# A change to a kernel

A Trainium2 kernel in raw Bass. Each change is traced through the code before it is run; then its result is given, and at the end why.

## The inputs

From the reference program:

~~~python
D_MODEL = 2048
BATCH = 1
SEQ = 256
DEPTH = 1
HEAD_DIM = 128
GRID_W = 64
Q_BLOCK = 128
EPS = 1e-6
A_HEADS = D_MODEL // (2 * HEAD_DIM)
A_KV_HEADS = A_HEADS // 4
A_GROUP = A_HEADS // A_KV_HEADS
A_ROPE_THETA = 10000.0
AXIAL_DIM = HEAD_DIM // 2
B_VDIM = 2 * HEAD_DIM
B_HEADS = D_MODEL // (2 * B_VDIM)
PARTIAL_ROPE_DIM = HEAD_DIM // 4
PARTIAL_ROPE_THETA = 500000.0
A_Q = A_HEADS * HEAD_DIM
A_KV = A_KV_HEADS * HEAD_DIM
B_QK = B_HEADS * 2 * HEAD_DIM
B_V = B_HEADS * B_VDIM
D_IN = A_Q + 2 * A_KV + 2 * B_QK + B_V
D_MIX = A_Q + B_V
D_FF = 5632
DEPTH_2 = 2
CTX_LEN = 256
POOL_WIDTH = D_MODEL // 4
CONV_WIDTH = D_MODEL // 4
NA_WIDTH = D_MODEL - POOL_WIDTH - CONV_WIDTH
MIX_WIDTH = POOL_WIDTH + NA_WIDTH + CONV_WIDTH
POOL_WINDOWS = (2, 4, 8, 16)
POOL_GROUP = POOL_WIDTH // len(POOL_WINDOWS)
NA_HEAD_DIM = 64
NA_HEADS = NA_WIDTH // NA_HEAD_DIM
NA_KH = 8
NA_KW = 16
ROPE_THETA = 10000.0
CONV_K = 31
NORM_EPS = 1e-6
LN_EPS = 1e-5
OFF_A_V = 0
def setup_inputs(seed=0):
    out = dict(first_inputs(seed))
    for name, value in second_inputs(seed + 1).items():
        if name != "x":
            out[name + "_2"] = value
    return out
def setup_inputs(seed=0):
    import zlib
    import numpy as np
    out = dict(_drawn_inputs(seed))
    spreads = {}
    factors = {'ffn1_norm': 5.081,
     'mix_norm': 3.025,
     'a_q_norm': 8.0,
     'a_k_norm': 8.0,
     'b_q_norm': 4.934,
     'b_k_norm': 4.578,
     'b_subln': 5.887,
     'ffn2_norm': 8.0,
     'out_norm': 2.875,
     'ctx_2': 2.794,
     'b_mod_2': 8.0,
     'norm_g_2': 8.0,
     'pool_scale_2': 4.243,
     'na_rpb_2': 24.703,
     'conv_dw_b_2': 57.762,
     'conv_ln_g_2': 42.021,
     'conv_ln_b_2': 64.0,
     'conv_pw_b_2': 60.247,
     'final_norm_g_2': 21.201}
    for name, (base, spread) in spreads.items():
        noise = np.random.default_rng([zlib.crc32(name.encode()), seed]).standard_normal(out[name].shape)
        drawn = base * np.exp(spread * noise) if base else spread * noise
        out[name] = __import__('jax').numpy.asarray(drawn.astype(out[name].dtype))
    for name, factor in factors.items():
        out[name] = (out[name] * factor).astype(out[name].dtype)
    return out
~~~

## The kernel

This version passes the check below. Parts that the changes do not touch are left out, as marked.

~~~python
from contextlib import ExitStack
import numpy as np
import concourse.bass as bass
from concourse import mybir
F32 = mybir.dt.float32
F32R = mybir.dt.float32r
ACT = mybir.ActivationFunctionType
ALU = mybir.AluOpType
AX = mybir.AxisListType.X
P = 128
D = 2048
KT = D // P
L = 256
CH = 512
# ... lines 15 to 18 left out
HD = 128
# ... lines 20 to 22 left out
NA_H, NA_D = 16, 64
GRID = 64
RPB_R, RPB_C = 15, 31
# ... lines 26 to 34 left out
def rope_tables():
    t = np.arange(L, dtype=np.float32)
    rows, cols = np.floor(t / GRID).astype(np.float32), (t % GRID).astype(np.float32)
# ... lines 38 to 41 left out
    def pair(dim):
        r, c = table(rows, dim, 10000.0), table(cols, dim, 10000.0)
        return [np.concatenate([r[k], c[k]], 1) for k in range(2)]
    a = pair(64)
    b = table(t, 32, 500000.0)
    n = [np.tile(m, (1, 2)) for m in pair(32)]
# ... lines 48 to 56 left out
def bias_rows(rpb):
    q, k = np.arange(GRID)[:, None], np.arange(GRID)[None, :]
    first = np.clip(q - 8, 0, GRID - 16)
    cols = np.clip(k - q + RPB_C // 2, 0, RPB_C - 1)
    rows = np.arange(6)[None, :] + 5 - np.arange(2)[:, None]
    b = rpb[:, :, rows[:, None, :, None], cols[None, :, None, :]]
# ... lines 63 to 67 left out
def build(nc, a, out, xs_dram):
    ctx = ExitStack()
    with ctx:
        sem_names = """raw0 raw1 raw2 raw3 hi_made lo_made pieces_used acc_done acc_taken tp_done tg_full tg_hi
            tg_lo ss_made var_made sd_made const_in rows_in cols_made cols_taken gate_act dve_step
# ... lines 73 to 79 stand in the diff
        base = (nc.sbuf_base + 63) // 64 * 64
        top = [base]
        def at(name, offset, shape, dt=F32):
            top[0] = max(top[0], base + offset + 4 * int(np.prod(shape[1:])))
            return nc.alloc_sbuf_tensor_at(name, shape, dt, offset=base + offset)
        K1 = 1024
# ... lines 86 to 88 left out
        H = 32 * K1
        Q = 96 * K1
        h1 = [at("h1_hi", H, [P, KT, L], F32R), at("h1_lo", H + 16 * K1, [P, KT, L], F32R)]
        x1 = at("x1", H + 48 * K1, [P, 2, D])
        zst = at("zst", H, [P, KT, 2 * L])
# ... lines 94 to 97 left out
        oT_hi = at("oT_hi", H + 32 * K1, [P, KT, L], F32R)
        oT_lo = [at(f"oT_lo{k}", Q + (20 + 8 * k) * K1, [P, KT // 2, L], F32R) for k in range(2)]
        cb = [at("cb0", Q + 96 * K1, [P, 2, KH]), at("cb1", H + 40 * K1, [P, 2, KH])]
        mw = at("mw", H + 32 * K1, [P, 2, KH])
# ... lines 102 to 118 left out
        hT = [at("hT_hi", H, [P, KT, 2 * L], F32R), at("hT_lo", H + 32 * K1, [P, KT, 2 * L], F32R)]
# ... lines 120 to 124 left out
        qkvg = at("qkvg", Q, [P, 4, 4, 2 * CH])
# ... lines 126 to 131 left out
        fgain = at("fgain", Q + 64 * K1, [P, D])
        yT = at("yT", Q + 64 * K1, [P, 4, 2, YW])
        cv = at("cv", Q + 73 * K1, [P, 4, 2 * L])
        ya = at("ya", Q + 83 * K1, [P, 4, CH])
# ... lines 136 to 142 stand in the diff
        rn = at("rn", H + 18 * K1, [P, 2, 2, P])
        zb = at("zb", H + 31 * K1, [P, 2, CH])
        sT = at("sT", H + 35 * K1, [P, 2, CH])
        cpw = at("cpw", H + 23 * K1, [P, 4, CH])
        cpb = at("cpb", H + 21 * K1, [P, CH])
        ball = at("ball", H + 39 * K1, [P, NA_H * 6 * GRID + L])
        bias = ball[:, 0:NA_H * 6 * GRID].rearrange("p (h n) -> p h n", n=6 * GRID)
        nil = ball[:, NA_H * 6 * GRID:]
# ... lines 151 to 188 left out
        acc = [ctx.enter_context(nc.psum_tensor(f"acc{i}", [P, CH], F32)) for i in range(4)]
        tp = [ctx.enter_context(nc.psum_tensor(f"tp{i}", [P, CH], F32)) for i in range(2)]
        cgw = ctx.enter_context(nc.psum_tensor("cgw", [P, 2, CH], F32))
        cg = [cgw[:, i, :] for i in range(2)]
# ... lines 193 to 216 left out
        for ly in range(2):
# ... lines 218 to 257 left out
        def wait(eng, name, value):
            if not isinstance(value, int) or value > 0:
                eng.wait_ge(S[name], value)
# ... lines 261 to 282 left out
        def hi_piece(act, g):
# ... lines 284 to 286 left out
            wait(act, "pieces_used", g + 1 - RING)
            act.activation(hi[:, g % RING, :], raw_piece(g), ACT.Copy).then_inc(S["hi_made"], 1)
# ... lines 289 to 298 left out
        def chunk_pieces(pe, src, nt, p0, kts, bank, free, after=None, before=None):
# ... lines 300 to 319 left out
        def bank_done(eng, ph, nt, c, t, kts=16):
# ... lines 321 to 338 left out
        def pair_cols(lap, u, off, width):
            first = lap * P + (u * P + off)
            return slice(first, first + width)
# ... lines 342 to 367 left out
        def _(sp):
            def unit(g, src):
                wait(sp, "lo_made", 4 * ((g - RING) // 2) + g % 2 + 3 if g >= RING else 0)
                sp.dma_start(raw[:, g % RING, :].rearrange("p (j n) -> p j n", j=2), src).then_inc(S[f"raw{g % RING}"], 16)
            def mod_load(n):
                wait(sp, "mod_done", n - 1)
                ly, m = divmod(n, MODS)
                cols = slice(m // 2 * P, (m // 2 + 1) * P)
# ... lines 376 to 414 left out
            for ly in range(2):
# ... lines 416 to 418 left out
                wait(sp, "acc_taken", phases[f"ca{ly}"].taken)
# ... lines 420 to 429 left out
                sp.dma_start(cpw[:], a["conv_pw_2"][ly].rearrange("(k p) n -> p k n", p=P)).then_inc(S["cf_in"], 16)
                sp.dma_start(cpb[:], row_bc(a["conv_pw_b_2"][ly:ly + 1, :], CH)).then_inc(S["cf_in"], 16)
# ... lines 432 to 444 left out
        def _(act):
# ... lines 446 to 474 left out
            def square(junk, src, dst):
                wait(act, "sq_made", squares[0])
# ... lines 477 to 503 left out
            def gate_up(ph, ly, extra):
                def u_hi(c, f):
                    act.wait_ge(S["tp_done"], ph.groups + 2 * c + f + 1)
                    act.activation(uT[0][:, 4 * c + 2 * f:4 * c + 2 * f + 2, :], tp[f][:].rearrange("p (k n) -> p k n", n=L),
                                   ACT.Copy).then_inc(S["tg_hi"], 1)
                for c in range(FC):
# ... lines 510 to 515 left out
                    wait(act, "tp_done", ph.groups + 2 * c)
                    for t in range(2):
                        gate_done(act, ph, c, 0, t)
                        act.activation(ub[:, t], acc[t][:], ACT.Silu, scale=rs[:, t:t + 1]).then_inc(S["gate_act"], 1)
# ... lines 520 to 558 left out
            def exps(q):
                act.wait_ge(S["m_ready"], q + 1)
                if 2 <= q < 10:
                    act.wait_ge(S["cg_done"], q - 1)
                elif q >= 12:
                    act.wait_ge(S["cg_done"], 9 + (q - 12) // 2)
# ... lines 565 to 571 left out
            def pt_copy(k):
                act.wait_ge(S["cg_done"], k + 1)
                if k >= 2:
                    act.wait_ge(S["o_done"], k - 1)
                act.activation(pt1[:, k % 2], tp[0][:].rearrange("p (k n) -> p k n", n=L),
                               ACT.Copy).then_inc(S["cg_taken"], 1)
            def head_hi(q):
                act.wait_ge(S["o_done"], q + 1)
                act.activation(oT_hi[:, q, :], tp[1][:, 0:L], ACT.Copy).then_inc(S["oh_hi"], 1)
            head_squares = [0]
            def head_square(pos, t, h):
                n = head_squares[0]
                wait(act, "hq_made", n - 7)
# ... lines 585 to 588 left out
            def at1_side(s):
# ... lines 590 to 604 left out
                for g in now(T_AT, s - 5):
                    act.wait_ge(S["tq_done"], g + 1)
                    c0 = TG[g][2]
                    act.activation(qkT[:, c0:c0 + 2, :], cg[TG[g][3]][:].rearrange("p (k n) -> p k n", n=L),
                                   ACT.Copy).then_inc(S["tq_taken"], 1)
# ... lines 610 to 620 left out
                for h in now((155, 156, 166, 167), s):
                    act.wait_ge(S["tp_done"], g0 + h + 1)
                    act.activation(oT_hi[:, 8 + 2 * h:10 + 2 * h, :], cg[h % 2][:].rearrange("p (k n) -> p k n", n=L),
                                   ACT.Copy).then_inc(S["tg_hi"], 1)
# ... lines 625 to 689 left out
            def ca0_side(c, j):
# ... lines 691 to 694 left out
                if j in (5, 7):
                    t = (5, 7).index(j)
                    act.wait_ge(S["rs_made"], 5)
                    act.activation(x4[:, t], x1[:, t], ACT.Copy, scale=zs[:, t:t + 1]).then_inc(S["x4_in"], 1)
# ... lines 699 to 713 left out
            cgs = 12
            for ly in range(2):
                nt = NT[ly]
                z_side = (ca0_side, ca1_side)[ly]
                def ca_side(c, j, ly=ly, nt=nt, z_side=z_side):
# ... lines 719 to 727 left out
                    if c == 3 and j in (2, 3, 8, 9):
# ... lines 729 to 732 left out
                        act.activation(yT[:, k, 0:nt // 2, PAD:PAD + L],
                                       tp[k % 2][:, 0:nt * P].rearrange("p (s n) -> p s n", n=L),
                                       ACT.Copy).then_inc(S["yt_taken"], 1)
                    if c == 3 and j in (11, 12, 15, 16):
                        g = (11, 12, 15, 16).index(j)
                        act.wait_ge(S["pl_done"], 4 * ly + g + 1)
                        act.activation(pdT[:, g, 0:nt * P], cg[g % 2][:, 0:nt * P], ACT.Copy).then_inc(S["pl_taken"], 1)
# ... lines 740 to 743 left out
                    if c == 0 and 5 <= j < 5 + nt:
                        act.wait_ge(S["acc_taken"], phases[f"ca{ly}"].taken + 5 * nt)
                        act.activation(gC[:, j - 5], ca[:, 2, j - 5], ACT.Silu).then_inc(S["gc_made"], 1)
                for k, (nm_, _, n_, _) in enumerate(SEGS[ly]):
# ... lines 748 to 763 stand in the diff
                    k = (4 if ly else 0) + t
                    act.wait_ge(S["cz_done"], k + 1)
                    if t >= 2:
                        act.wait_ge(S["pw_done"], k - 1)
                    for c in range(4):
                        ins = act.activation(sT[:, t % 2, c * P:(c + 1) * P], cg[t % 2][:, c * P:(c + 1) * P], ACT.Silu,
# ... lines 770 to 778 stand in the diff
                        act.activation(pr[:, u % 2], pr[:, u % 2], ACT.Exp, bias=nm[:, u % 2, 0:1], scale=-1.0,
                                       accum_out=sm[:, u % 2, 0:1]).then_inc(S["p_made"], 1)
                    else:
                        for t in range(2):
                            ins = act.activation(pr[:, u % 2, t * L:(t + 1) * L], acc[u % 2][:, t * L:(t + 1) * L],
# ... lines 784 to 786 left out
                def na_pt(lap, u):
                    act.wait_ge(S["pt_done"], lap * U + (u0 + u + 1))
                    act.wait_ge(S["o_done"], lap * U + (12 + max(u0 + u - 1, 0)))
# ... lines 790 to 803 stand in the diff
                na_laps(act, step, nt)
                units += 8 * U
                cgs += 16
                def o_hi(n, ly=ly, nt=nt):
                    ph = phases[f"mx{ly}"]
                    act.wait_ge(S["tp_done"], ph.turns + n + 1)
                    act.activation(hT[0][:, kt_of(n), 0:nt * P], o_bank(nt, n), ACT.Copy).then_inc(S["tg_hi"], 1)
                def o2_side(c, j, ly=ly, nt=nt):
                    if c == 0 and j < 16:
                        o_hi(j)
                    for i in gate_at(nt, c, j - 6):
                        who, k = strip_of(nt, i)
                        act.wait_ge(S["gs_done"], 8 * ly + i + 1)
                        act.activation(gatb[:, who, k * CH:(k + 1) * CH], cg[i % 2][:], ACT.Copy).then_inc(S["gs_taken"], 1)
# ... lines 818 to 840 left out
            act.activation(x4[:, 0], x4[:, 0], ACT.Copy, scale=zs[:, 0:1]).then_inc(S["y_made"], 1)
# ... lines 842 to 845 left out
        def _(dve):
            link = Link(dve, S["dve_step"])
# ... lines 848 to 852 left out
            def sum_squares(nt):
# ... lines 854 to 857 left out
                dve.tensor_scalar(rs[:, 0:nt], ss[:, 0:nt], 1.0 / D, EPS, ALU.mult, ALU.add).then_inc(S["var_made"], 1)
# ... lines 859 to 870 left out
            def modulation(ly, c):
# ... lines 872 to 878 left out
                dve.scalar_tensor_tensor(out=mA[:, c], in0=mA[:, c], scalar=1.0, in1=vec[:, (3 + ly) * KT:(4 + ly) * KT],
                                         op0=ALU.add, op1=ALU.mult).then_inc(S["mods_made"], 1)
# ... lines 881 to 888 left out
            def z_diag(a, n):
                dve.wait_ge(S["rs_made"], norms[0])
                dve.tensor_tensor(sdg[:, 0:n], ident[:].unsqueeze(1).broadcast_to([P, n, P]),
                                  zs[:, a:a + n].unsqueeze(2).broadcast_to([P, n, P]), ALU.mult).then_inc(S["s_diag"], 1)
            def z_full(ph, src, n, streams):
                f0 = ph.fulls + later(streams)
                wait(dve, "tg_lo", ph.groups - ph.fulls + f0 + n - 1)
                cols = slice(streams[0] * L, (streams[-1] + 1) * L)
                dve.tensor_tensor(tm2[:, n % 2, cols], src[:, kt_of(n), cols], cg[0][:, cols], ALU.mult)\
                   .then_inc(S["tg_full"], 1)
            def z_lo(ph, n, streams):
                kt = kt_of(n)
                dve.wait_ge(S["tg_hi"], ph.groups + later(streams) + n + 1)
                for who in streams:
                    cols = slice(who * L, (who + 1) * L)
# ... lines 904 to 907 left out
            def mod_part(n):
# ... lines 909 to 911 left out
                wait(dve, "mod_done", n)
# ... lines 913 to 918 left out
            def gate_up(ph, gates, ly, extra):
                def u_lo(c, f):
                    cols = slice(4 * c + 2 * f, 4 * c + 2 * f + 2)
# ... lines 922 to 939 left out
            def down_proj(ph, ly, after):
                for c in range(4):
# ... lines 942 to 947 left out
                    for t in range(2):
                        bank_done(dve, ph, 2, c, t, DK)
                        xv = x1[:, t, c * CH:(c + 1) * CH]
                        dve.scalar_tensor_tensor(out=xv, in0=acc[2 * (c % 2) + t][:], scalar=0.5, in1=xv, op0=ALU.mult,
                                                 op1=ALU.add).then_inc(S["acc_taken"], 1)
# ... lines 953 to 967 left out
            dve.tensor_copy(vec[:], acc[0][:, 0:NV]).then_inc(S["cols_taken"], 1)
# ... lines 969 to 1010 left out
            def axial_tables(k):
                g = gbc[:, k].rearrange("p (b s n) -> p b s n", b=2, s=2)
                dve.tensor_tensor(tA[:, k, 0], ropa[:, 0], both_tiles(gbc[:, k], HD), ALU.mult)
                for t in range(2):
                    dst, sn = (v.rearrange("p (b s n) -> p b s n", b=2, s=2) for v in (tA[:, k, 1, t], ropa[:, 1, t]))
# ... lines 1016 to 1027 left out
            def swapped(pos, t):
                nh, k, x = 4 if pos else 2, int(pos in (0, 3, 5)), qk_src(pos, t)
                for hf in range(2):
                    if pos < 3:
                        xv, rv = (v.rearrange("p (h b s n) -> p h b s n", b=2, s=2, n=32) for v in (x, rp2[:, 0:nh * HD]))
                        sn = tA[:, k, 1, t].rearrange("p (b s n) -> p b s n", b=2, s=2)[:, :, hf, :]
                        ins = dve.tensor_tensor(rv[:, :, :, hf, :], xv[:, :, :, 1 - hf, :],
                                                sn.unsqueeze(1).broadcast_to([P, nh, 2, 32]), ALU.mult)
                    else:
                        d0, d1 = 16 * hf, 16 * (1 - hf)
                        xv, rv = x.rearrange("p (h n) -> p h n", n=HD), rp2[:, 0:nh * 32].rearrange("p (h n) -> p h n", n=32)
# ... lines 1039 to 1041 left out
            def rotated(pos, t):
                nh, k, x = 4 if pos else 2, int(pos in (0, 3, 5)), qk_src(pos, t)
                xv = x.rearrange("p (h n) -> p h n", n=HD)
# ... lines 1045 to 1053 left out
            def k_scaled(pos, t):
                nh, c0 = (2, 0) if pos == 0 else (4, 4 * pos - 2)
                xv = qk_src(pos, t).rearrange("p (h n) -> p h n", n=HD)
# ... lines 1057 to 1179 left out
            def x_add(c, t):
                xv = x1[:, t, c * CH:(c + 1) * CH]
                dve.tensor_tensor(xv, acc[2 * (c % 2) + t][:], xv, ALU.add).then_inc(S["acc_taken"], 1)
# ... lines 1183 to 1205 left out
            def d2_side(c, j):
# ... lines 1207 to 1213 left out
                if c == 3 and j == 32:
                    z_sums(4, 6, 4)
                    dve.tensor_scalar(zv[:, 4:6], zv[:, 4:6], 1.0 / D, EPS, ALU.mult, ALU.add).then_inc(S["var_made"], 1)
# ... lines 1217 to 1225 left out
            dve.scalar_tensor_tensor(out=zv[:, 2:4], in0=zv[:, 0:2], scalar=EPS, in1=zv[:, 2:4], op0=ALU.mult,
                                     op1=ALU.add).then_inc(S["var_made"], 1)
# ... lines 1228 to 1264 left out
            for ly in range(2):
                nt = NT[ly]
                def ca_take(i, t, ly=ly):
                    if i == 0 and t == 0:
                        dve.wait_ge(S["xs_out"], 16 * (ly + 1))
                    dve.tensor_copy(ca[:, CA[i][1], t], acc[t][:]).then_inc(S["acc_taken"], 1)
                z_side = (ca0_side, ca1_side)[ly]
                def ca_side(c, j, ly=ly, nt=nt, z_side=z_side):
# ... lines 1273 to 1277 left out
                    if c == 3 and j in (4, 5, 6, 7):
                        k = 4 * ly + j - 4
                        dve.tensor_scalar(cv[:, j - 4], ones[:, 0:1].broadcast_to([P, 2 * L]), cvec[:, k:k + 1], None,
                                          ALU.mult).then_inc(S["conv_step"], 1)
                    if c == 4 and j in (9, 10, 14, 15)[:nt]:
# ... lines 1283 to 1287 left out
                        link(dve.tensor_tensor(ya[:, t], cg[t % 2][:], psc[:], ALU.mult))
# ... lines 1289 to 1292 left out
                for nm_, c0, n_, snt in SEGS[ly]:
                    def tap(i, s, c0=c0):
                        j = i + c0
                        dve.wait_ge(S["conv_step"], j * 16 + (132 * ly + s + 1))
                        c, kk = s % 4, s // 4
                        yv = yT[:, c, 0:ns_, bass.ds(j * 4 + kk, L)]
                        av = cv[:, c, 0:nt * P].rearrange("p (s n) -> p s n", n=L)
                        dve.scalar_tensor_tensor(out=av, in0=yv, scalar=dw[:, ly, bass.ds(j * 16 + s, 1)], in1=av,
                                                 op0=ALU.mult, op1=ALU.add).then_inc(S["conv_step"], 1)
                    def take4(i, t, c0=c0):
                        dve.tensor_copy(qkvg[:, c0 // 2, t, bass.ds(i * CH, CH)], acc[t][:]).then_inc(S["acc_taken"], 1)
                    stream(phases[f"s{ly}{nm_}"], n_, snt, take4, extra=tap)
                for t in range(nt):
                    dve.wait_ge(S["cf_done"], (4 if ly else 0) + t + 1)
                    link(dve.bn_stats(bn[:, t], acc[t][:]))
                for t in range(nt):
                    ins = dve.bn_aggr(mv[:, t], bn[:, t])
                link(ins)
                dve.tensor_scalar(sv[:, 0:nt], mv[:, 0:nt, 1], LN_EPS, None, ALU.add).then_inc(S["z_made"], 1)
                dve.wait_ge(S["cf_sd"], ly + 1)
                link(dve.reciprocal(sv[:, 0:nt], sv[:, 0:nt]))
                U = 6 if nt == 4 else 4
                u0, kinds = units, kinds_of(nt)
# ... lines 1316 to 1338 stand in the diff
                        e, t = kinds[u % U]
                        if u % U == 0:
                            dve.wait_ge(S["bias_in"], 64 * (ly + 1))
                            dve.wait_ge(S["nil_made"], ly + 1)
# ... lines 1343 to 1345 left out
                        dve.tensor_tensor_reduce(pr[:, u % 2].rearrange("p (s n) -> p s n", n=L),
                                                 acc[u % 2][:].rearrange("p (s n) -> p s n", n=L), both, -1.0, 3e38, ALU.add,
                                                 ALU.min, nm[:, u % 2, 0:1]).then_inc(S["m_ready"], 1)
                    else:
                        link(dve.tensor_reduce(mx[:, u % 2], acc[u % 2][:].rearrange("p (t n) -> p t n", n=L), AX,
                                               ALU.max))
                        dve.tensor_scalar(nm[:, u % 2], mx[:, u % 2], -1.0, None, ALU.mult).then_inc(S["m_ready"], 1)
                def na_sum(lap, u):
                    dve.wait_ge(S["p_made"], lap * U + (16 + u0 + u + 1))
                    dve.wait_ge(S["o_taken"], lap * U + (ot0 + u - 1))
                    link(dve.reciprocal(rr[:, u % 2], sm[:, u % 2]) if kinds[u % U][1] == 2 else
                         dve.reciprocal(rr[:, u % 2, 0:1], sm[:, u % 2, 0:1]))
                def na_out(lap, u):
                    e, t = kinds[u % U]
                    dve.wait_ge(S["o_done"], lap * U + (12 + u0 + u + 1))
                    for k, tt in enumerate((2, 3) if t == 2 else (t,)):
                        gv = qkvg[:, 3, tt, pair_cols(lap, u // U, e * NA_D, NA_D)]
                        ins = dve.scalar_tensor_tensor(out=gv, in0=acc[2 + u % 2][:, k * NA_D:(k + 1) * NA_D],
                                                       scalar=rr[:, u % 2, k:k + 1], in1=gv, op0=ALU.mult, op1=ALU.mult)
# ... lines 1365 to 1387 stand in the diff
                        cols = slice(k * L, (k + 1) * L)
                        ins = dve.tensor_tensor(r2[k], tp[t % 2][:, cols], cpb[:, cols], ALU.add)
                    link(ins)
                    for k in range(2):
                        cols = slice(k * L, (k + 1) * L)
                        ins = dve.tensor_tensor(gC[:, t, cols], r2[k], gC[:, t, cols], ALU.mult)
                    ins.then_inc(S["yc_made"], 1)
                for t in range(nt):
                    if t >= 2:
                        dve.wait_ge(S["cz_done"], (4 if ly else 0) + t - 1)
                    dve.tensor_scalar(zb[:, t % 2], acc[t][:], mv[:, t, 0:1], sv[:, t:t + 1], ALU.subtract,
# ... lines 1399 to 1410 stand in the diff
                na_max(0, 0)
                na_max(0, 1)
                na_laps(dve, step, nt)
                units += 8 * U
                def o_low(n, ly=ly, nt=nt):
                    dve.wait_ge(S["tg_hi"], phases[f"mx{ly}"].groups + n + 1)
                    cols = slice(0, nt * P)
                    dve.tensor_tensor(hT[1][:, kt_of(n), cols], o_bank(nt, n), hT[0][:, kt_of(n), cols].bitcast(F32),
# ... lines 1419 to 1421 left out
                def add_gated(i, t, ly=ly, nt=nt):
                    cols = bass.ds(i * CH, CH)
# ... lines 1424 to 1428 left out
                    dve.tensor_tensor(tm2[:, t % 2], acc[t][:], gatb[:, t // 2, cols], ALU.mult)\
# ... lines 1430 to 1432 left out
                    xv = x4[:, t, cols]
                    dve.tensor_tensor(xv, tm2[:, t % 2], xv, ALU.add).then_inc(S["acc_taken"], 1)
                def o2_side(c, j, ly=ly, nt=nt):
                    if c == 0 and j < 16:
                        o_low(j)
                    for i in gate_at(nt, c, j):
                        who, k = strip_of(nt, i)
                        wait(dve, "gs_done", 8 * ly + i - 1)
# ... lines 1441 to 1459 left out
                dve.tensor_scalar(zv[:, 0:2], zv[:, 0:2], 1.0 / D, EPS, ALU.mult, ALU.add).then_inc(S["var_made"], 1)
# ... lines 1461 to 1471 left out
            dve.tensor_scalar(zv[:, 0:2], zv[:, 0:2], 1.0 / D, EPS, ALU.mult, ALU.add).then_inc(S["var_made"], 1)
# ... lines 1473 to 1477 left out
        def _(pe):
# ... lines 1479 to 1482 left out
            def z_turn(src, t0, d0):
                for f in range(2):
                    z_turned[0] += 1
                    wait(pe, "zt_taken", z_turned[0] - 2)
                    for k in range(2):
                        for t in range(2):
                            cols = slice(d0 + (2 * f + k) * P, d0 + (2 * f + k + 1) * P)
# ... lines 1490 to 1495 left out
            def begin(ph):
                pe.wait_ge(S["tg_lo"], ph.groups)
                wait(pe, "acc_taken", ph.taken)
            def x_turn(ph, c, ready=None):
                if ready:
                    ready()
                for f in range(2):
                    wait(pe, "tg_lo", ph.groups + 2 * c + f - 1 if c else ph.groups)
# ... lines 1504 to 1510 left out
            def gate_up(ph, nph, gates, turn):
# ... lines 1512 to 1521 left out
                for c in range(FC):
                    p0 = ph.pieces + 32 * c
                    for j in range(32):
# ... lines 1525 to 1528 left out
                        for t in range(2):
                            if kt == 0 and c == 0:
                                wait(pe, "acc_taken", ph.taken - 3 + 2 * half + t)
# ... lines 1532 to 1555 left out
            def stream(ph, src, chunks, nt, before):
                for c in range(chunks):
                    chunk_pieces(pe, src, nt, ph.pieces + 16 * c, 16, acc,
                                 lambda t, c=c: wait(pe, "acc_taken", ph.taken + nt * (c - 1) + t + 1 if c else
                                                     ph.taken + min(t + 1 - before, 0)))
            def stream2(ph, src, chunks, after, ready=None):
                for c in range(chunks):
                    def free(t, c=c):
                        wait(pe, "acc_taken", ph.taken + 2 * (c - 2) + t + 1)
# ... lines 1565 to 1577 left out
            pe.transpose(acc[0][:, 0:NV], vrow[:], ident[0:NV, 0:NV]).then_inc(S["cols_made"], 1)
# ... lines 1579 to 1628 left out
            def turn_p(k, pv):
# ... lines 1630 to 1632 left out
                else:
                    pe.wait_ge(S["cg_taken"], k)
# ... lines 1635 to 1637 left out
                ins.then_inc(S["cg_done"], 1)
            def head_values(q):
                pe.wait_ge(S["cg_taken"], q + 1)
                wait(pe, "oh_lo", q)
# ... lines 1642 to 1645 left out
            def diff_values(h):
                pe.wait_ge(S["cg_taken"], 9 + h)
# ... lines 1648 to 1689 left out
            for c, kt0, n in O_PARTS:
# ... lines 1691 to 1694 left out
                for k in range(n):
                    kt = kt0 + kt_of(k)
                    pe.wait_ge(S["lo_made"], ph.pieces + i + 1)
                    for t in range(2):
                        if kt == 0:
                            pe.wait_ge(S["acc_taken"], ph.taken + (-1, -3, 1, 3)[c] + t)
                        tt = slice(t * P, (t + 1) * P)
# ... lines 1702 to 1741 left out
            units, cgs = 0, 12
            for ly in range(2):
                nt = NT[ly]
                def ca_side(c, j, ly=ly, nt=nt):
                    if ly:
                        ca1_side(c, j)
                    if (c, j) == (2, 13) or (c, j) == (3, 3):
                        c0 = 0 if c == 2 else 2
                        pe.wait_ge(S["glu_made"], 4 * ly + nt)
                        wait(pe, "zt_taken", z_turned[0])
# ... lines 1752 to 1770 left out
                    if c == 4 and j in (4, 5, 10, 11)[:nt]:
# ... lines 1772 to 1776 left out
                        for g in range(4):
                            ins = pe.matmul(cg[t % 2][:, g * P:(g + 1) * P], pdT[:, g, t * P:(t + 1) * P], wpool[:, g, :],
# ... lines 1779 to 1787 left out
                fill(cg[0], 4)
                pe.wait_ge(S["conv_step"], 132 * (ly + 1))
                pe.wait_ge(S["yt_taken"], 4 * (ly + 1))
                for t in range(nt):
                    pe.wait_ge(S["acc_taken"], phases[f"mx{ly}"].taken - nt + t + 1)
                    for c in range(4):
                        ins = pe.transpose(acc[t][:, c * P:(c + 1) * P], cv[:, c, t * P:(t + 1) * P], ident[:])
                    ins.then_inc(S["cf_done"], 1)
                def normed_turn(t):
                    pe.wait_ge(S["z_made"], (5 if ly else 0) + t + 2)
                    if t >= 2:
                        pe.wait_ge(S["s_made"], (4 if ly else 0) + t - 1)
                    for c in range(4):
                        ins = pe.transpose(cg[t % 2][:, c * P:(c + 1) * P], zb[:, t % 2, c * P:(c + 1) * P], ident[:])
                    ins.then_inc(S["cz_done"], 1)
                def pointwise(t):
                    k = (4 if ly else 0) + t
                    pe.wait_ge(S["s_made"], k + 1)
                    if t >= 2:
                        pe.wait_ge(S["yc_made"], k - 1)
                    for c in range(4):
                        ins = pe.matmul(tp[t % 2][:], sT[:, t % 2, c * P:(c + 1) * P], cpw[:, c, :], start=(c == 0),
                                        stop=(c == 3))
# ... lines 1811 to 1836 stand in the diff
                    for j in range(4):
                        src = pr[:, u % 2, j * P:(j + 1) * P] if kinds[u % U][1] < 2 else \
                            pr[:, u % 2, (j % 2) * L + j // 2 * P:(j % 2) * L + j // 2 * P + P]
                        ins = pe.transpose(tp[u % 2][:, j * P:(j + 1) * P], src, ident[:])
                    ins.then_inc(S["pt_done"], 1)
                def na_values(lap, u):
# ... lines 1843 to 1845 left out
                    for k in range(1 if t < 2 else 2):
                        js = range(4) if t < 2 else range(2)
                        for j in js:
                            lh = pt[:, u % 2, j * P:(j + 1) * P] if t < 2 else \
                                pt[:, u % 2, j * L + k * P:j * L + (k + 1) * P]
                            ins = pe.matmul(acc[2 + u % 2][:, k * NA_D:(k + 1) * NA_D], lh,
                                            qkvg[:, 2, j if t < 2 else 2 + j, pair_cols(lap, u // U, e * NA_D, NA_D)],
# ... lines 1853 to 1862 stand in the diff
                fill(cg[0], 6)
                normed_turn(0)
                for t in range(nt):
                    if t + 1 < nt:
                        normed_turn(t + 1)
                    if t == 0:
# ... lines 1869 to 1876 stand in the diff
                na_turn(0, 0)
                na_laps(pe, step, nt)
                units += 8 * U
                cgs += 16
                pe.wait_ge(S["pt_taken"], units)
                ring = 8 // nt
                def o_turn(n, ly=ly, nt=nt, ring=ring, units=units):
# ... lines 1884 to 1888 left out
                    for t in range(nt):
                        src = ya[:, t, kt * P:(kt + 1) * P] if kt < 4 else gC[:, t, (kt - 12) * P:(kt - 11) * P] \
                            if kt >= 12 else qkvg[:, 3, t, (kt - 4) * P:(kt - 3) * P]
# ... lines 1892 to 1895 left out
                def o2_side(c, j, ly=ly, nt=nt, ring=ring, o_turn=o_turn):
                    if c == 0 and j + ring < 16:
                        o_turn(j + ring)
                    for i in gate_at(nt, c, j - 1):
                        pe.wait_ge(S["gate_diag"], 8 * ly + i + 1)
                        wait(pe, "gs_taken", 8 * ly + i - 1)
                        pe.matmul(cg[i % 2][:], ones[:], dg[:, i % 2], start=True, stop=True).then_inc(S["gs_done"], 1)
# ... lines 1903 to 1924 left out
        def _(pool):
            def gain_load(c):
                wait(pool, "w_made", 2 * c)
# ... lines 1928 to 1950 left out
            for ly in range(2):
# ... lines 1952 to 1957 left out
                if ly == 1:
                    pool.wait_ge(S["conv_step"], 132)
                    pool.wait_ge(S["tg_full"], phases["n41"].fulls + 16 + 6)
# ... lines 1961 to 1967 stand in the diff
    return [(e, t) for e in range(2) for t in ((0, 1, 2) if nt == 4 else (0, 1))]
def kernel(**inputs):
    import concourse.bacc as bacc
# ... lines 1971 to 1977 left out
    arrays.update(cosa=cosa, sina=sina, cosb=cosb, sinb=sinb, cosn=cosn, sinn=sinn, pmat=pool_matrices(),
                  ident=np.eye(P, dtype=np.float32))
# ... lines 1980 to 1986 left out
~~~

## The check

Each version is built for the chip and then run in the instruction-level simulator with its race detector on. The run must end, and the outputs must be finite and agree with the reference within bounds. A version can fail by a data race, a semaphore race, a deadlock, NaN or inf, wrong values, a read of memory that it has not written, or a refusal by the build. The simulator fills memory that was never written with NaN and refuses most reads of bytes that still belong to an earlier tile. The race detector takes semaphore waits and drains, with what follows from them, as order. Queue order serves between TensorE's matmuls and transposes, except in the row-tile case below; on another engine it does not order a compute instruction's write after an earlier compute instruction's read, whatever the distance. It also counts as data races, when nothing orders them, two engines on one PSUM bank and 32-partition quadrant, reads included; two matmuls from different row tiles of one tiling mode into one bank and quadrant; and two Pool instructions in which different Q7 cores both read or both write the same 16 partitions, the cores being counted from each operand's start partition. A wait on an engine's compute instruction covers its earlier compute instructions. Most reads of SBUF or PSUM bytes last written under another tensor's name are refused, padding included.

## Change 1, to the kernel above

~~~diff
--- before.py
+++ after.py
@@ -73,7 +73,7 @@
              x_in0 x_in1 x_in2 x_in3 sq_made oh_hi oh_lo rope_in roped qk_ss qk_sd cg_done cg_taken s_done m_ready p_made pn_made
             o_done o_taken lam_e ob_made x4_in xs_out ctx_in c_raw modw0 modw1 mod_done silu_c
             ca_const_in glu_made gates_made yt_done yt_taken pl_done pl_taken py_done py_taken pad_made
-            conv_step cf_in cf_done z_made cz_done s_made pw_done yc_made na_in bias_in nil_made
+            conv_step cf_in cf_done z_made cz_done s_made pw_done yc_made na_in bias_in nil_made zero_made q1_taken rot_made
             st_dve st_act pt_done pt_taken gs_done gs_taken x4r_in fin_in y_out gate_diag rs_made cf_sd zt_done zt_taken w_made og_in s_diag sbc_done mods_made y1_made sig_made ag_made gc_made hq_made tq_done tq_taken
             tmp_made y_made""".split()
         S = {n: ctx.enter_context(nc.semaphore(n)) for n in sem_names}
@@ -136,7 +136,10 @@
         gC = at("gC", Q + 91 * K1, [P, 4, CH])
         dg = at("dg", Q + 83 * K1, [P, 2, CH])
         st = at("st", H, [P, 8, P])
-        T = at("T", H + 4 * K1, [P, 2 * CH])
+        Tq = [[at("Tq00", H + 4 * K1, [P, CH]), at("Tq01", Q + 81 * K1, [P, CH])],
+              [at("Tq10", H + 31 * K1, [P, CH]), at("Tq11", H + 33 * K1, [P, CH])]]
+        Tk = [at("Tk0", H + 6 * K1, [P, CH]), at("Tk1", H + 35 * K1, [P, CH])]
+        rot = at("rot", Q + 64 * K1, [P, 2, 2, 2, P])
         pr = at("pr", H + 8 * K1, [P, 2, CH])
         pt = at("pt", H + 12 * K1, [P, 2, CH])
         ropn = at("ropn", H + 16 * K1, [P, 2, 2, P])
@@ -748,16 +751,16 @@
                     stream(phases[f"s{ly}{nm_}"].pieces, n_, after=gate_c if k == 0 else None)
                 U = 6 if nt == 4 else 4
                 u0, kinds = units, kinds_of(nt)
-                def stage_ctx(lap, n):
-                    act.wait_ge(S["cg_done"], lap * 2 + (cgs + 2 * n))
-                    cols = pair_cols(lap, n, 0, P)
+                def stage_ctx(p):
+                    act.wait_ge(S["cg_done"], cgs + 2 * p)
+                    cols = slice(p * P, (p + 1) * P)
                     ins = act.activation(st[:, 4:6], qkvg[:, 1, 2:4, cols], ACT.Copy)
                     if nt == 4:
                         ins = act.activation(st[:, 6:8], qkvg[:, 0, 2:4, cols], ACT.Copy)
                     ins.then_inc(S["st_act"], 1)
                 act.wait_ge(S["acc_taken"], phases[f"mx{ly}"].taken)
                 act.activation(qkvg[:, 3, 0:nt], qkvg[:, 3, 0:nt], ACT.Silu).then_inc(S["gates_made"], 1)
-                stage_ctx(0, 0)
+                stage_ctx(0)
                 act.wait_ge(S["z_made"], (5 if ly else 0) + 1)
                 act.activation(sv[:, 0:nt], sv[:, 0:nt], ACT.Sqrt).then_inc(S["cf_sd"], 1)
                 for t in range(nt):
@@ -770,9 +773,11 @@
                                              scale=cvec[:, 8 + 4 * ly + c:9 + 4 * ly + c],
                                              bias=cvec[:, 16 + 4 * ly + c:17 + 4 * ly + c])
                     ins.then_inc(S["s_made"], 1)
-                def take_k(lap, n):
-                    act.wait_ge(S["cg_done"], lap * 2 + (cgs + 2 * n + 2))
-                    act.activation(T[:, CH:2 * CH], cg[1][:], ACT.Copy).then_inc(S["cg_taken"], 1)
+                def take_k(p):
+                    act.wait_ge(S["cg_done"], cgs + 2 * p + 2)
+                    if p == 1:
+                        act.wait_ge(S["pw_done"], (4 if ly else 0) + nt)
+                    act.activation(Tk[p % 2][:], cg[1][:], ACT.Copy).then_inc(S["cg_taken"], 1)
                 def na_exp(lap, u):
                     act.wait_ge(S["m_ready"], lap * U + (16 + u0 + u + 1))
                     if kinds[u % U][1] < 2:
@@ -790,14 +795,14 @@
                     act.activation(pt[:, u % 2], tp[u % 2][:], ACT.Copy).then_inc(S["pt_taken"], 1)
                 def step(lap, k, end):
                     if k == 1 and end > U:
-                        stage_ctx(lap, 1)
+                        stage_ctx(lap + 1)
+                    if k == U - 2 and end > U:
+                        take_k(lap + 1)
                     if k + 1 < end:
                         na_exp(lap, k + 1)
-                    if k == U - 2 and end > U:
-                        take_k(lap, 1)
                     if k < end:
                         na_pt(lap, k)
-                take_k(0, 0)
+                take_k(0)
                 na_exp(0, 0)
                 na_exp(0, 1)
                 na_pt(0, 0)
@@ -1316,23 +1321,31 @@
                 ot0 = B_HEADS + u0
                 dve.wait_ge(S["acc_taken"], phases[f"mx{ly}"].taken)
                 cg0 = 12 + 16 * ly
-                def rope(lap, n, s):
-                    if s == 0:
-                        dve.wait_ge(S["cg_done"], lap * 2 + (cg0 + 2 * n))
-                    xv = qkvg[:, s, 0:2, pair_cols(lap, n, 0, P)]
-                    link(dve.tensor_tensor(rn[:, 0], xv, ropn[:, 0], ALU.mult))
-                    xh, rh, sh = (v.rearrange("p t (b h n) -> p t b h n", h=2, n=16) for v in (xv, rn[:, 1], ropn[:, 1]))
-                    for hf in range(2):
-                        link(dve.tensor_tensor(rh[:, :, :, hf, :], xh[:, :, :, 1 - hf, :], sh[:, :, :, hf, :], ALU.mult))
-                    ins = dve.tensor_tensor(st[:, 2 * s:2 * s + 2], rn[:, 0], rn[:, 1], ALU.add)
-                    if s == 0:
-                        link(ins)
+                def rope(p, r):
+                    xv = qkvg[:, 0:2, 0:2, p * P:(p + 1) * P]
+                    cv_, sn = (ropn[:, i].unsqueeze(1).broadcast_to([P, 2, 2, P]) for i in range(2))
+                    if r == 0:
+                        wait(dve, "st_dve", 8 * ly + p)
+                        dve.tensor_tensor(rot[:, 0], xv, cv_, ALU.mult).then_inc(S["rot_made"], 1)
+                    elif r < 3:
+                        hf = r - 1
+                        xh, sh = (v.rearrange("p s t (b h n) -> p s t b h n", h=2, n=16) for v in (xv, rot[:, 1]))
+                        sn_h = ropn[:, 1].rearrange("p t (b h n) -> p t b h n", h=2, n=16)
+                        for i in range(2):
+                            ins = dve.tensor_tensor(sh[:, i, :, :, hf, :], xh[:, i, :, :, 1 - hf, :], sn_h[:, :, :, hf, :],
+                                                    ALU.mult)
+                        ins.then_inc(S["rot_made"], 1)
                     else:
-                        ins.then_inc(S["st_dve"], 1)
-                def take_q(lap, n):
-                    dve.wait_ge(S["cg_done"], lap * 2 + (cg0 + 2 * n + 1))
-                    dve.tensor_scalar(T[:, 0:nt * P], cg[0][:, 0:nt * P], NA_D ** -0.5, None,
+                        dve.wait_ge(S["rot_made"], 3 * (8 * ly + p + 1))
+                        dve.wait_ge(S["cg_done"], cg0 + 2 * p)
+                        dve.tensor_tensor(st[:, 0:4].rearrange("p (s t) n -> p s t n", s=2), rot[:, 0], rot[:, 1],
+                                          ALU.add).then_inc(S["st_dve"], 1)
+                def take_q(p):
+                    dve.wait_ge(S["cg_done"], cg0 + 2 * p + 1)
+                    dve.tensor_scalar(Tq[p % 2][0][0:NA_D, 0:nt * P], cg[0][0:NA_D, 0:nt * P], NA_D ** -0.5, None,
                                       ALU.mult).then_inc(S["cg_taken"], 1)
+                    dve.tensor_scalar(Tq[p % 2][1][NA_D:P, 0:nt * P], cg[0][NA_D:P, 0:nt * P], NA_D ** -0.5, None,
+                                      ALU.mult).then_inc(S["q1_taken"], 1)
                 def na_max(lap, u):
                     dve.wait_ge(S["s_done"], lap * U + (16 + u0 + u + 1))
                     if kinds[u % U][1] < 2:
@@ -1365,23 +1378,22 @@
                     ins.then_inc(S["o_taken"], 1)
                 def step(lap, k, end):
                     na_sum(lap, k - 1)
-                    if k == 1 and end > U:
-                        rope(lap, 1, 0)
+                    if k == U - 2 and end > U:
+                        take_q(lap + 1)
                     if k + 1 < end:
                         na_max(lap, k + 1)
-                    if k == U - 2 and end > U:
-                        take_q(lap, 1)
+                    if lap == 0 and k == 1:
+                        rope(1, 3)
+                    if lap < 6:
+                        for r in ((0,) if k == U - 3 else (1, 2) if k == U - 1 else (3,) if k == U else ()):
+                            rope(lap + 2, r)
                     na_out(lap, k - 1)
-                    if k == 1 and end > U:
-                        rope(lap, 1, 1)
                 dve.wait_ge(S["gc_made"], 4 * ly + nt)
                 def conv_gate(t):
                     if t == 0:
                         dve.wait_ge(S["cf_in"], 32 * (ly + 1))
                     dve.wait_ge(S["pw_done"], (4 if ly else 0) + t + 1)
-                    if t == 0:
-                        dve.wait_ge(S["st_dve"], 8 * ly + 1)
-                    else:
+                    if t:
                         dve.wait_ge(S["yc_made"], (4 if ly else 0) + t)
                     r2 = rn[:, 0].rearrange("p t n -> p (t n)"), rn[:, 1].rearrange("p t n -> p (t n)")
                     for k in range(2):
@@ -1399,12 +1411,14 @@
                                       ALU.mult).then_inc(S["z_made"], 1)
                     if t == 1:
                         dve.wait_ge(S["na_in"], 32 * (ly + 1))
-                        rope(0, 0, 0)
-                        rope(0, 0, 1)
+                        for r in range(4):
+                            rope(0, r)
                     if t >= 2:
                         conv_gate(t - 2)
                 conv_gate(nt - 2)
-                take_q(0, 0)
+                take_q(0)
+                for r in range(3):
+                    rope(1, r)
                 conv_gate(nt - 1)
                 dve.wait_ge(S["yc_made"], (4 if ly else 0) + nt)
                 dve.wait_ge(S["gates_made"], ly + 1)
@@ -1811,26 +1825,32 @@
                     ins.then_inc(S["pw_done"], 1)
                 U = 6 if nt == 4 else 4
                 u0, kinds = units, kinds_of(nt)
-                def staged(lap, n):
-                    pe.wait_ge(S["st_dve"], lap + (8 * ly + n + 1))
-                    pe.wait_ge(S["st_act"], lap + (8 * ly + n + 1))
-                    pe.wait_ge(S["cg_taken"], lap * 2 + (cgs + 2 * n))
+                def staged(p):
+                    pe.wait_ge(S["st_dve"], 8 * ly + p + 1)
+                    pe.wait_ge(S["st_act"], 8 * ly + p + 1)
+                    pe.wait_ge(S["cg_taken"], cgs + 2 * p)
+                    wait(pe, "q1_taken", 8 * ly + p)
                     for m, tiles in enumerate(((0, 1, 6, 7)[:nt], (2, 3, 4, 5))):
                         for k, tt in enumerate(tiles):
                             ins = pe.transpose(cg[m][:, k * P:(k + 1) * P], st[:, tt], ident[:])
                         ins.then_inc(S["cg_done"], 1)
                 def na_scores(lap, u):
                     e, t = kinds[u % U]
-                    r = slice(e * NA_D, (e + 1) * NA_D)
+                    pair = lap + u // U
+                    q, kk = Tq[pair % 2][e], Tk[pair % 2]
+                    if u % U == U // 2:
+                        pe.wait_ge(S["q1_taken"], 8 * ly + pair + 1)
                     if u % U == 0:
+                        if pair == 1:
+                            pe.wait_ge(S["zero_made"], 4 * ly + 4)
                         pe.wait_ge(S["cg_taken"], lap * 2 + (cgs + 2 * (u // U) + 2))
                     pe.wait_ge(S["p_made"], lap * U + (16 + u0 + u - 1))
                     if t < 2:
-                        ins = pe.matmul(acc[u % 2][:], T[r, t * P:(t + 1) * P], T[r, CH:2 * CH], start=True, stop=True)
+                        ins = pe.matmul(acc[u % 2][:], q[:, t * P:(t + 1) * P], kk[:], start=True, stop=True)
                     else:
                         for tt in range(2):
-                            ins = pe.matmul(acc[u % 2][:, tt * L:(tt + 1) * L], T[r, L + tt * P:L + (tt + 1) * P],
-                                            T[r, CH + L:2 * CH], start=True, stop=True)
+                            ins = pe.matmul(acc[u % 2][:, tt * L:(tt + 1) * L], q[:, L + tt * P:L + (tt + 1) * P],
+                                            kk[:, L:2 * L], start=True, stop=True)
                     ins.then_inc(S["s_done"], 1)
                 def na_turn(lap, u):
                     pe.wait_ge(S["p_made"], lap * U + (16 + u0 + u + 1))
@@ -1853,10 +1873,10 @@
                                             start=(j == 0), stop=(j == js[-1]))
                     ins.then_inc(S["o_done"], 1)
                 def step(lap, k, end):
+                    if k == U - 2 and end > U:
+                        staged(lap + 1)
                     if k + 1 < end:
                         na_scores(lap, k + 1)
-                    if k == U - 2 and end > U:
-                        staged(lap, 1)
                     if k < end:
                         na_turn(lap, k)
                     na_values(lap, k - 1)
@@ -1869,8 +1889,9 @@
                         pe.wait_ge(S["cf_in"], 32 * (ly + 1))
                     if t == nt - 1:
                         pe.wait_ge(S["s_made"], (4 if ly else 0) + nt)
-                        staged(0, 0)
+                        staged(0)
                     pointwise(t)
+                pe.wait_ge(S["zero_made"], 4 * ly + 2)
                 na_scores(0, 0)
                 na_scores(0, 1)
                 pe.wait_ge(S["yc_made"], (4 if ly else 0) + nt)
@@ -1961,7 +1982,14 @@
                 pool.memset(yT[:, :, :, 0:PAD], 0.0).then_inc(S["pad_made"], 1)
                 pool.memset(yT[:, :, :, PAD + L:YW], 0.0).then_inc(S["pad_made"], 1)
                 pool.wait_ge(S["na_in"], 32 * (ly + 1))
-                pool.memset(nil, 0.0).then_inc(S["nil_made"], 1)
+                for n in range(2):
+                    if n:
+                        pool.wait_ge(S["cz_done"], 4 if ly == 0 else 6)
+                    pool.memset(Tq[n][0][NA_D:P, :], 0.0).then_inc(S["zero_made"], 1)
+                    pool.memset(Tq[n][1][0:NA_D, :], 0.0).then_inc(S["zero_made"], 1)
+                    pool.wait_ge(S["zero_made"], 4 * ly + 2 * n + 2)
+                    if n == 0:
+                        pool.memset(nil, 0.0).then_inc(S["nil_made"], 1)
             pool.wait_ge(S["tg_lo"], phases["o21"].groups)
             pool.dma_start(fgain[:], row_bc(a["final_norm_g_2"], D)).then_inc(S["fin_in"], 16)
 def kinds_of(nt):
~~~

### Trace

1. Hunks in order.
- Semaphores `zero_made`, `q1_taken`, `rot_made` added.
- `T` replaced by `Tq[2][2]`, `Tk[2]`; new `rot` at Q+64K.
- ACT: `stage_ctx(p)`, `take_k(p)` into `Tk[p % 2]` with a `pw_done` wait for p = 1; `take_k` moved ahead of `na_exp`.
- DVE: `rope(p, r)` in four parts through `rot`; `take_q` writes two half-partition tiles; `step` reordered; `conv_gate(0)` loses its `st_dve` wait; prologue adds `rope(1, 0..2)`.
- PE: `staged(p)` waits `q1_taken`; `na_scores` contracts over 128 partitions, waits `zero_made`; `staged` moved ahead of `na_scores`.
- Pool: four memsets of `Tq` halves; `nil` memset inside the loop.

2. Byte ranges (each `[P, CH]` tile is 2K).
- `Tq00` H+4..6K and `Tk0` H+6..8K: the old `T`.
- `Tq10` H+31..33K, `Tq11` H+33..35K: `zb[:, 0]` and `zb[:, 1]`.
- `Tk1` H+35..37K: `sT[:, 0]`.
- `Tq01` Q+81..83K: `cv` is 4·512·4 = 8K, Q+73..81K, and `ya` starts at Q+83K, so a gap among the printed buffers, but inside `fgain` (Q+64..72K)? No, above it.
- `rot` 8·128·4 = 4K, Q+64..68K: over `yT`.
`cb0` already lies at Q+96K, so the top does not move.

3. The form of `lap`. The old code writes `lap * 2 + (cgs + 2 * n)`, which would suit a register. The new code uses `Tk[p % 2]` and `if lap < 6`, which need Python integers. `na_laps` is left out. The `wait` helper accepts non-integers, and the passing `pair_cols` uses a plain `slice` on `lap * P`; the printed lines do not settle it.

4. New DVE operands in `rope`. r = 0: `xv` is `[P, 2, 2, P]` with a broadcast second input, three free dims. r = 1, 2: the view `p s t b h n` has b = 4; indexing `[:, i, :, :, hf, :]` leaves `[P, 2, 4, 16]`, three free dims. `take_q`'s second instruction reads PSUM partitions 64..127 and writes SBUF 64..127, one tensor input, fp32. All SBUF input pairs start at partition 0. Legal.

5. Is `rot` ordered after the reads of `yT`? The taps read `yT` and raise `conv_step`; PE waits `132 * (ly + 1)`, DVE waits `cf_done` before `bn_stats`. Closed. Counts: `rot_made` gains 3 per pair; r = 3 waits `3 * (8 * ly + p + 1)`: p = 0 → 3, p = 7 → 24, ly = 1, p = 0 → 27. r = 0 waits `st_dve >= 8 * ly + p`, the previous r = 3 that read `rot`; r = 1, 2 follow that wait in the queue. Pair 1's r = 0 waits `st_dve >= 1`, given by `rope(0, 3)`. Pairs 2..7 come from laps 0..5, r = 3 at `k == U`, which the passing `k < end` guards indicate is reached. Eight increments per layer.

6. `rope(p, 3)` overwriting `st[:, 0:4]`: waits `cg_done >= cg0 + 2p`, the end of `staged(p - 1)`. For `rope(2, 3)` at lap 0, k = U: `staged(1)` was issued at k = U−2 and needs `st_dve >= 2` from lap 0, k = 1. No cycle. The removed wait in `conv_gate(0)` guarded `rn`, which `rope` no longer touches.

7. `Tk1` over `sT[:, 0]`: `take_k(1)` waits `pw_done >= (4 if ly else 0) + nt`, all pointwise reads done. `Tk[p % 2]` rewrite for p ≥ 2: waits `cg_done` of `staged(p)`, later on PE than the scores of pair p−2. Closed by that wait. `take_q` is covered the same way through `cg0 + 2p + 1`.

8. `Tq10`, `Tq11` over `zb`: Pool waits `cz_done >= 4` (ly 0, nt = 4) or 6 (4 + 2 turns), every transpose of `zb` done. Next layer's `zb` writes follow PE's scores through `cf_done`. Closed.

9. Pool against Pool. The check counts cores from each operand's start partition. `Tq[n][0][64:128]` is written by cores 0..3 on partitions 64..127; `Tq[n][1][0:64]` by cores 0..3 on 0..63: disjoint. `nil` covers all 128, so partitions 64..79 belong to core 4 there and to core 0 in the `Tq00` memset. Sequence for ly = 0:
- `Tq00[64:128]`, `Tq01[0:64]`, wait `zero_made >= 2`, then `nil`: ordered.
- n = 1: wait `cz_done >= 4`, then `Tq10[64:128]`. Is that ordered after the `nil` memset? No Pool line waits `nil_made`. The only printed wait on it is DVE's in `na_max`, after all `zb` writes. `cz_done >= 4` follows from PE's `normed_turn(3)`, which waits `z_made` and `s_made`; neither depends on `nil_made`. So `nil` (core 4 writes partitions 64..79) and `Tq10[64:128]` (core 0 writes partitions 64..79) are unordered in the printed lines.
The Trainium skill, "GPSIMD Engine Reference", states that consecutive Pool instructions are no barrier between Q7 cores. The two memsets hit different bytes; the check's rule is worded on partitions, with reads against reads included, which points to bytes not mattering. The added `pool.wait_ge(S["zero_made"], ...)` between `Tq` and `nil` closes one direction only.
A second pair: the `yT` pad memsets (all 128 partitions) precede `Tq00[64:128]` with only the `na_in` wait, a DMA semaphore. Whether the `ropn` load is issued behind `pad_made` depends on SP lines left out; SP's printed wait is `acc_taken` of the `ca` phase.

10. `Tq00` and `Tq01` memsets against earlier users. `Tq00` lies in `hT_hi` (H..H+32K), read by the projection matmuls; `ropn` at H+16K lies there too, so `na_in` must already follow those reads. That closes `Tq00`. For `Tq01`, buffers of lines 102–131 are left out.

11. PSUM `cg[0]`: DVE's second read raises `q1_taken`, and `staged(p)` waits `q1_taken >= 8 * ly + p` before overwriting. ACT reads `cg[1]`, another bank. Scores for e = 1 start at `u % U == U // 2` (3 of 6, 2 of 4) and wait `8 * ly + pair + 1`. `staged(p)` at k = U−2 needs `cg_taken >= cgs + 2p` from pair p−1, long issued. Score matmuls now use the whole array, so no row tiles remain.

12. Values. The zero half of `Tq` cancels the other head's rows of `Tk`; `zero_made` waits 2 and 4 (6, 8 for ly = 1) precede the first reads. For nt = 2 only columns 0..256 are read, all written. Both halves carry the tile's own name.

13. Weighing. Counts, values and PE/ACT/DVE hazards close. What stays open is step 9: the `nil` memset followed by `Tq10[64:128]` with only a `cz_done` wait, unordered on every schedule, in layer 0 before any score. It counts if the Pool rule ignores byte overlap, as its wording suggests. The forecast is a data race.

Verdict before the run: it fails with a data race (chance of passing: 27 in 100).

### Result

The version failed with a data race.

~~~text
RaceCondition: Serialization hazard (Pool instruction with Q7 core 4 writing SBUF partitions 64-79 then Pool instruction with Q7 core 0 writing SBUF partitions 64-79): the earlier instruction is Pool instruction #31 and engine Pool is only synchronized with Pool instructions through #30 when the current instruction issues; two Q7 cores both reading, or both writing, the same 16 SBUF partitions at the same time can corrupt data and hang the Pool engine (seen on trn2 hardware). Make the Pool engine wait for the earlier instruction's completion before it issues the current one.
Earlier instruction:
I-33915 :  PL Memset wait:S[zero_made]>=2 out=[dt.float32@ball_121_set+6144:[[6400, 128], [1, 256]]] mode=Const constant=0  update:S[nil_made]++1
Current instruction:
I-33917 :  PL Memset wait:S[cz_done]>=4 out=[dt.float32@Tq10_108_set+32768:[[512, 64], [1, 512]]] mode=Const constant=0  update:S[zero_made]++1
~~~

## Trying a fix

Step 9 found this fault. Instruction #31 is the `nil` memset, core 4 on partitions 64-79; `Tq10` has core 0 there and waits only `cz_done` >= 4. Pool must wait for `nil_made` >= `ly + 1` first. That one line in the loop mends both layers.

~~~diff
--- before.py
+++ after.py
@@ -1985,4 +1985,5 @@
                 for n in range(2):
                     if n:
+                        pool.wait_ge(S["nil_made"], ly + 1)
                         pool.wait_ge(S["cz_done"], 4 if ly == 0 else 6)
                     pool.memset(Tq[n][0][NA_D:P, :], 0.0).then_inc(S["zero_made"], 1)
~~~

`nil_made` rises once a layer, before this wait, so `ly + 1` is reached without help from another engine and no cycle arises. Both `Tq[1]` memsets then follow `nil`; the closing `zero_made` wait covers the next layer. The pad memsets before `Tq00` were not flagged in layer 0, and layer 1 likely has the same order. The remaining risk is a hidden fault in the new laps or a left-out user of `Tq01` or `rot`. A pass is more likely. Chance of passing: 77 in 100.

The patched version passed the check.

The pass confirms step 9's pair and that nothing else in the version trips the check; the patched version was not run on a chip. The patch cures the fault: it gives up only the overlap of the `nil` memset with the `Tq10` memset. The same wait could stand directly behind the `nil` memset. That left-out lines likely order layer 1's pad memsets was a guess, which the pass bears out without showing the order.

## Why change 1 failed

The rule that decides the case comes from the check's description: two Pool instructions may not have different Q7 cores write the same 16 partitions unordered. Bytes do not matter: `nil` lies at H+63K and `Tq10` at H+31K, and the pair was still reported. Before the change, the printed Pool lines had no half-partition memset behind the `nil` memset.

On trn2 such a meeting has been seen to corrupt data and hang the engine; whether the two meet depends on timing, and this version was not run on a chip.

The trace in hindsight. Step 9 decided it and holds. The result settles step 13's doubt: the Pool rule ignores byte overlap. The second suspicion in step 9, the pad memsets before `Tq00`, stands unchanged in the patched version and raised nothing, so something orders it, likely left-out lines. That pass also settles step 3 (the build accepts `lap` in `Tk[p % 2]` and `lap < 6`) and step 10's `Tq01`, both left open on unprinted lines. Step 5 inferred that `k == U` is reached without `na_laps` printed, and step 10 inferred what `na_in` follows.

To carry over. When a change adds or moves Pool compute instructions whose operands start at different partitions, number the Q7 cores from each operand's start partition for every pair that no wait orders, neighbours or not, across loop trips too. Where different cores both read or both write the same 16 partitions, require an explicit Pool drain between the two or a Pool wait that follows from the earlier instruction's completion, on its own semaphore or on one raised behind it, even where the bytes are disjoint.
